# A change to a kernel

A Trainium2 kernel in raw Bass. Each change is traced through the code before it is run; then its result is given, and at the end why.

## The inputs

From the reference program:

~~~python
D_MODEL = 1024
BATCH = 1
SEQ = 256
DEPTH = 1
SB_HEADS = 8
SB_HEAD_DIM = 64
SB_WIDTH = SB_HEADS * SB_HEAD_DIM
SB_BLOCK = 128
POOL_WINDOWS = (2, 4, 8, 16)
POOL_GROUPS = 4
POOL_GROUP_DIM = 64
POOL_WIDTH = POOL_GROUPS * POOL_GROUP_DIM
GM_GROUPS = 4
GM_GROUP_DIM = 64
GM_WIDTH = GM_GROUPS * GM_GROUP_DIM
GM_CHUNK = 128
N_BRANCH = 3
D_FF = 4 * D_MODEL
RMS_EPS = 1e-6
IN_SIZES = (SB_WIDTH, SB_WIDTH, SB_WIDTH, POOL_WIDTH, GM_WIDTH, GM_WIDTH, N_BRANCH * D_MODEL)
D_IN = sum(IN_SIZES)
IN_SPLITS = tuple(int(s) for s in np.cumsum(IN_SIZES)[:-1])
DEPTH_2 = 2
N_MIXERS = 2
N_CONV_LAYERS = (DEPTH_2 + 1) // 2
N_ATTN_LAYERS = DEPTH_2 // 2
N_HEADS = 16
HEAD_DIM = D_MODEL // N_HEADS
MOBA_BLOCK = 256
MOBA_TOP_K = 3
Q_CHUNK = 64
CONV_WIDTH = 31
D_FF_2 = 4 * D_MODEL
N_MOD = 6
EPS = 1e-6
_drawn_inputs = setup_inputs
def setup_inputs(seed=0):
    out = dict(first_inputs(seed))
    for name, value in second_inputs(seed + 1).items():
        if name != "x":
            out[name + "_2"] = value
    return out
def setup_inputs(seed=0):
    import zlib
    import numpy as np
    out = dict(_drawn_inputs(seed))
    spreads = {}
    factors = {'gm_gain': 4.664,
     'b_spatial': 3.01,
     'mix_norm_g_2': 3.805,
     'conv_b_in_2': 8.0,
     'conv_dw_b_2': 8.0,
     'conv_ln_g_2': 4.692,
     'conv_ln_b_2': 8.0,
     'conv_b_out_2': 8.0,
     'attn_q_norm_g_2': 8.0,
     'attn_k_norm_g_2': 8.0}
    for name, (base, spread) in spreads.items():
        noise = np.random.default_rng([zlib.crc32(name.encode()), seed]).standard_normal(out[name].shape)
        drawn = base * np.exp(spread * noise) if base else spread * noise
        out[name] = __import__('jax').numpy.asarray(drawn.astype(out[name].dtype))
    for name, factor in factors.items():
        out[name] = (out[name] * factor).astype(out[name].dtype)
    return out
~~~

## The kernel

This version passes the check below. Parts that the changes do not touch are left out, as marked.

~~~python
from contextlib import ExitStack
import numpy as np
import concourse.bass as bass
from concourse import mybir
ALU = mybir.AluOpType
ACT = mybir.ActivationFunctionType
AX = mybir.AxisListType
F32 = mybir.dt.float32
F32R = mybir.dt.float32r
I32 = mybir.dt.int32
P = 128
SEQ = 256
TT = SEQ // P
D = 1024
KT = D // P
# ... lines 16 to 21 left out
HD = 64
# ... lines 23 to 32 left out
U_OUT = 25
U_MLP = (29, 73, 121)
U_CIN, U_COUT = 61, 69
U_QKV, U_WO = 105, 117
N_UNITS = 153
C_ID, C_ONE, C_TRI, C_M01, C_KEEP, C_NEG, C_DIST, C_END = 0, 128, 256, 384, 512, 640, 768, 1152
PARAMS = {}
# ... lines 40 to 66 left out
def build_kernel(nc, x, w_in, w_pool, pool_scale, gm_gain, w_spatial, b_spatial, w_br_sb, w_br_pool,
# ... lines 68 to 73 left out
    with ctx:
# ... lines 75 to 91 left out
        X = place("X", [P, TT, D])
# ... lines 93 to 97 left out
        modT = place("modT", [P, 96])
        cond = place("cond", [P, 16])
        stat = place("stat", [P, 352])
# ... lines 101 to 105 left out
        big = area("big", 33792)
# ... lines 107 to 109 left out
        ada_raw = ada_area("ada_raw", 0, [P, 2, 4, 512])
        ada_acc = acc_area("ada_acc", 0, [P, 512])
        row_a = row_area("row_a", 0, [P, D])
# ... lines 113 to 120 stand in the diff
        prow = big("prow", 16384, [P, 4, P])
        wsrow = big("wsrow", 18432, [P, 4, P])
        gate = big("gate", 0, [P, 6, TT, 512])
# ... lines 124 to 151 left out
        ps = ctx.enter_context(nc.psum_tensor("ps", [P, 8, 512], F32))
        ident = cst[:, C_ID:C_ID + P]
# ... lines 154 to 159 left out
        def par(name, j=0, n=1):
            at = PARAMS[name][0] + j
            return pcol[:, at:at + n]
        def sem(name):
            return ctx.enter_context(nc.semaphore(name))
# ... lines 165 to 167 left out
        used = sem("used")
# ... lines 169 to 171 left out
        ada_kept = sem("ada_kept")
# ... lines 173 to 183 left out
        pool_chain = sem("pool_chain")
        par_tr = sem("par_tr")
        par_ok = sem("par_ok")
# ... lines 187 to 192 stand in the diff
        tr_done = sem("tr_done")
        hT_hi = sem("hT_hi")
        hT_lo = sem("hT_lo")
        relu_done = sem("relu_done")
# ... lines 197 to 199 left out
        row_bc = sem("row_bc")
        row_kept = sem("row_kept")
# ... lines 202 to 223 left out
        merged = sem("merged")
# ... lines 225 to 248 left out
        ss_post = sem("ss_post")
# ... lines 250 to 260 left out
        def act_step(act, u, i=None, j=None):
            act.wait_ge(used, u + 1)
            if not isinstance(u, int) or u + RING < N_UNITS:
                split_hi(act, u + RING, slot_of(u, j))
        def dve_step(dve, u, j=None):
            if not isinstance(u, int) or u + RING < N_UNITS:
                split_lo(dve, u + RING, slot_of(u, j))
        def slot_of(u, j):
            return (u if j is None else j) % RING
        def load(sp, n, src, j=None):
# ... lines 271 to 274 left out
            sp.dma_start(dst, src).then_inc(raw_landed[slot], 16)
        def rows3(w):
            return w.rearrange("(k p) n -> p k n", p=P)
        def unit_w(pe, u, j, act_h, act_l, k0, bank, first, nk=4):
# ... lines 279 to 282 left out
            for ct in range(UNIT // nk // P):
                o = ps[:, bank + ct // 2, (ct % 2) * SEQ:(ct % 2 + 1) * SEQ]
                c = slice(ct * P, (ct + 1) * P)
                for k in range(nk):
                    mm(pe, o, wh[:, k, c], act_h[:, k0 + k], first and k == 0 and ct % 2 == 0)
                    mm(pe, o, wh[:, k, c], act_l[:, k0 + k])
                    last = mm(pe, o, wl[:, k, c], act_h[:, k0 + k])
# ... lines 290 to 296 stand in the diff
            wl = lo[:, slot].rearrange("p (k n) -> p k n", k=nk)
            parts = UNIT // nk // cols
            for tt in range(TT):
                t = slice(tt * P, (tt + 1) * P)
                for c in range(parts):
                    o = outs(tt, c)
                    n = slice(c * cols, (c + 1) * cols)
                    for k in range(nk):
# ... lines 305 to 328 stand in the diff
                if mod is not None and k % 2:
                    if k > 1:
                        act.wait_ge(hT_lo, 8 * b + k - 1)
                    nc.scalar.activation(lo_tmp[:, 1], tr_bank(k), ACT.Identity, bias=bias(k),
                                         scale=scale(k)).then_inc(hT_full, 1)
                nc.scalar.activation(hTh[:, k], tr_bank(k), ACT.Identity, bias=bias(k),
                                     scale=scale(k)).then_inc(hT_hi, 1)
        def hT_dve(dve, fill, b, scale, bias, mod=None):
            for k in range(KT):
                if k % 2 == 0:
                    dve.wait_ge(hT_hi, 8 * b + k + 2)
                if scale is None:
                    nc.vector.tensor_tensor(hTl[:, k], tr_bank(k), hTh[:, k].bitcast(F32),
                                            ALU.subtract).then_inc(hT_lo, 1)
                elif bias is None:
                    nc.vector.scalar_tensor_tensor(out=hTl[:, k], in0=tr_bank(k), scalar=scale(k),
                                                   in1=hTh[:, k].bitcast(F32), op0=ALU.mult,
                                                   op1=ALU.subtract).then_inc(hT_lo, 1)
                else:
                    if k % 2:
                        dve.wait_ge(hT_full, 4 * mod + k // 2 + 1)
                    else:
                        link(dve, nc.vector.tensor_scalar(lo_tmp[:, 0], tr_bank(k), scale(k), bias(k),
                                                          ALU.mult, ALU.add))
                    nc.vector.tensor_tensor(hTl[:, k], lo_tmp[:, k % 2], hTh[:, k].bitcast(F32),
                                            ALU.subtract).then_inc(hT_lo, 1)
        links = {"dve": 0, "act": 0, "pool": 0}
        def link(dve, ins):
            links["dve"] += 1
            ins.then_inc(dve_chain, 1)
            dve.wait_ge(dve_chain, links["dve"])
        def link_act(act, ins):
            links["act"] += 1
            ins.then_inc(act_chain, 1)
            act.wait_ge(act_chain, links["act"])
        def link_pool(pool, ins):
# ... lines 365 to 371 stand in the diff
            link(dve, nc.vector.tensor_scalar(y.bitcast(I32), y.bitcast(I32), -1.0, RSQRT_MAGIC,
                                              ALU.mult, ALU.add))
            link(dve, nc.vector.tensor_scalar(v, v, -0.5, None, ALU.mult))
            for _ in range(3):
                link(dve, nc.vector.tensor_tensor(a, y, y, ALU.mult))
                link(dve, nc.vector.tensor_tensor(a, a, v, ALU.mult))
# ... lines 378 to 445 stand in the diff
                                 skip_group_check=True)
            def first(c, u, j, chunk):
# ... lines 448 to 458 stand in the diff
                second(0, n + 2, s + 2, 2 * i + (8 * m + 1))
                if m < 2:
# ... lines 461 to 463 left out
                if m < 2:
                    ada_sum(pe, ada_loop(m, i)[1][0])
# ... lines 466 to 472 stand in the diff
                nc.scalar.activation(relu[:], ps[:, 4:6].rearrange("p b n -> p (b n)"),
                                     ACT.Relu).then_inc(relu_done, 1)
            def hi_of(par_, chunk):
                act.wait_ge(sq_done, chunk + 1)
# ... lines 477 to 482 stand in the diff
            hi_of(0, 8 * m)
            def body(u, s, js, chunk):
                for j in js:
                    if j % 4 == 1 and j < len(js) - 1:
                        act.wait_ge(used, u + (j + 1))
                        relu_of(chunk + j // 4)
                    act_step(act, u + j, j=s + j)
                    if j % 4 == 1 and j < len(js) - 1:
# ... lines 491 to 497 stand in the diff
                if free:
                    pool.wait_ge(hid_lo, chunk)
                nc.gpsimd.tensor_tensor(sqr[:], relu[:], relu[:], ALU.mult).then_inc(sq_done, 1)
# ... lines 501 to 505 left out
        ADA_MAP = [[(2, 0, 8), (3, 0, 9)], [(10, 0, 10), (11, 0, 11)], [(22, 1, 10), (23, 1, 11)]]
# ... lines 507 to 513 left out
        def ada_sum(pe, number):
            pe.wait_ge(ada_step, number * 8 + 16)
            pe.wait_ge(ada_kept, number + 1)
            for q in range(4):
                last = nc.tensor.matmul(ps[:, 6, q:q + 1], ada_acc[:, q * P:(q + 1) * P],
                                        ones[:, 0:1], start=True, stop=True)
            last.then_inc(ada_cols, 1)
        def ada_unit(dve, number, h):
            dve.wait_ge(ada_landed[h], number * 16 + 16)
            for k in range(4):
                step = number * 8 + (8 + 4 * h + k)
                w, s = ada_raw[:, h, k], cond[:, 4 * h + k:4 * h + k + 1]
                if h == 0 and k == 0:
                    ins = nc.vector.tensor_scalar(ada_acc[:], w, s, None, ALU.mult)
                else:
                    dve.wait_ge(ada_step, step)
                    ins = nc.vector.scalar_tensor_tensor(out=ada_acc[:], in0=w, scalar=s, in1=ada_acc[:],
                                                         op0=ALU.mult, op1=ALU.add)
# ... lines 532 to 542 stand in the diff
            at = bass.ds(c * 4 + 48 * layer, 4)
            nc.vector.tensor_tensor(modT[:, at], ps[:, 6, 0:4], ada_bT[:, at], ALU.add).then_inc(ada_kept, 1)
        def mlp_dve(dve, m):
            u0 = U_MLP[m]
            def lo_of(par_, chunk):
                dve.wait_ge(hid_hi, chunk + 1)
# ... lines 549 to 554 left out
            def body(u, s, js, chunk, ada):
                for j in js:
                    if ada is not None and j % 2 == 0:
                        ada_unit(dve, ada[j // 4][0], j // 2 % 2)
                    dve_step(dve, u + j, j=s + j)
                    if j % 4 == 1 and j < len(js) - 1:
                        lo_of(1 - j // 4, chunk + j // 4)
                    if ada is not None and j in (3, 7):
                        ada_keep(dve, ada[j // 7])
# ... lines 564 to 570 stand in the diff
            def first(n, j, c, h):
                load(sp, n, v1[:, 4 * h:4 * h + 4, bass.ds(c * 512, 512)], j)
            def second(n, j, c, h):
                load(sp, n, v2[:, bass.ds(c * 4, 4), h * 512:h * 512 + 512], j)
# ... lines 575 to 602 left out
        def mod_shift(layer, vec, k):
            return modT[:, (layer * 6 + vec) * 8 + k:(layer * 6 + vec) * 8 + k + 1]
        def mod_scale(layer, vec, k):
            return mod_shift(layer, vec + 1, k)
# ... lines 607 to 621 left out
        def pair(bank):
            return ps[:, bank:bank + 2]
        def row(v, n=D):
# ... lines 625 to 627 left out
        def _(sp):
# ... lines 629 to 667 left out
            for tt in range(TT):
                sp.wait_ge(x_ver, 2 * 5 + tt + 1)
                sp.dma_start(out[0, tt * P:(tt + 1) * P, :], X[:, tt]).then_inc(out_sem, 16)
            sp.wait_ge(out_sem, 32)
        @block.tensor
        def _(pe):
            pe.wait_ge(par_in, 16 * N_PAR_DMAS)
            pe.wait_ge(cst_in, 16)
            for g, (at, n) in enumerate(((0, N_MISC), (128, 96), (256, 124), (380, 124))):
                nc.tensor.transpose(ps[:, 0, at:at + n], prow[0:n, g], ident[0:n, 0:n])
# ... lines 678 to 684 stand in the diff
                unit_w(pe, 2 * c, None, hTh, hTl, 0, bank, True)
                if c == 0:
                    pe.wait_ge(hT_lo, 8)
# ... lines 688 to 727 left out
            for s in range(12):
# ... lines 729 to 745 left out
                if s == 9:
# ... lines 747 to 751 left out
                    last.then_inc(mix_done, 1)
                    pe.wait_ge(vn_ok, 1)
                    for g4 in range(4):
                        r = slice(HD * (g4 % 2), HD * (g4 % 2) + HD)
                        for tt in range(TT):
                            at = (g4 // 2) * SEQ + tt * P
                            last = mm(pe, ps[r, 6, at:at + P], gv[:, tt, g4 * HD:(g4 + 1) * HD],
                                      wsT[:, g4], True)
                    last.then_inc(mix_done, 1)
            pe.wait_ge(gate_kept, 6)
            pe.wait_ge(o_lo, 6)
            for c in range(2):
                unit_x(pe, U_BR + c, None, hidh, hidl, 0, lambda tt, _, c=c: ps[:, 2 * c + tt], True)
            pe.wait_ge(o_lo, 8)
# ... lines 766 to 801 stand in the diff
                last = mm(pe, ps[:, 4, 0:SEQ], ones, cacc[:, k], k == 0)
            last.then_inc(cs_sum, 1)
            pe.wait_ge(cs_sq, 1)
            for k in range(KT):
# ... lines 806 to 816 stand in the diff
                    pe.wait_ge(qk_kept, c - 1)
                for h in range(2):
                    unit_x(pe, U_QKV + 2 * c + h, None, hTh, hTl, 4 * h,
                           lambda tt, _: ps[:, chunk_bank(c) + tt], h == 0)
            def qk_transposes(src, first):
                pe.wait_ge(qk_n, 1 + first // 4)
                for f in range(4):
                    if first + f >= 2:
                        pe.wait_ge(qk_T, first + f - 1)
                    for k in (2 * f, 2 * f + 1):
                        for tt in range(TT):
                            at = (k % 2) * SEQ + tt * P
                            last = nc.tensor.transpose(ps[:, 6 + f % 2, at:at + P],
                                                       src[:, tt, k * P:(k + 1) * P], ident)
# ... lines 831 to 837 stand in the diff
            qk_transposes(Ks, 4)
            qkv(5)
            pe.wait_ge(row_kept, 3)
            for s in range(PAIRS + 3):
# ... lines 842 to 850 left out
                if 2 <= s < PAIRS + 2:
# ... lines 852 to 857 left out
                    for i in range(2):
                        for q in range(3):
                            c = slice(q * P, (q + 1) * P)
                            last = nc.tensor.transpose(ps[:, 2 + i, c], aS[:, k % 3, i, c], ident)
                    last.then_inc(s_tr, 1)
                if s >= 3:
                    k = s - 3
                    pe.wait_ge(s_pT, k + 1)
                    if k >= 2:
                        pe.wait_ge(hT_lo, 56 + k - 1)
                    for i in range(2):
                        r, v = slice(HD * i, HD * i + HD), slice((2 * k + i) * HD, (2 * k + i + 1) * HD)
                        mm(pe, ps[r, k % 2, 0:SEQ], Vs[:, 0, v], aT[:, k % 2, i, 0:SEQ], True)
# ... lines 871 to 878 stand in the diff
            for name, src in PAR_SRC:
                at, n = PARAMS[name]
# ... lines 881 to 884 left out
                else:
                    v = src.rearrange("a (k p) -> (a k) p", p=P)
                    act.dma_start(prow[at % P:at % P + n, at // P], v).then_inc(par_in, 16)
            act.dma_start(wsrow[:], w_spatial[0].rearrange("g t p -> t g p")).then_inc(par_in, 16)
            act.dma_start(inv[:], inv_count).then_inc(misc_in, 16)
            act.dma_start(gm_row[:], row(gm_gain[0])).then_inc(misc_in, 16)
# ... lines 891 to 942 left out
            for s in range(12):
# ... lines 944 to 955 left out
                if s % 2:
                    g = s // 2
                    nc.scalar.activation(gate[:, g], pair(chunk_bank(g)), ACT.Copy).then_inc(gate_kept, 1)
            act.wait_ge(o_val, 1)
            for k in range(2):
                nc.scalar.activation(hidh[:, 6 + k], gt[:, 0, k * SEQ:(k + 1) * SEQ], ACT.Copy).then_inc(o_hi, 1)
            act.wait_ge(mix_done, 1)
            for k in range(2):
                nc.scalar.activation(hidh[:, 4 + k], ps[:, 5, k * SEQ:(k + 1) * SEQ], ACT.Copy,
                                     scale=par("pool_scale", k)).then_inc(o_hi, 1)
            act.wait_ge(gate_kept, 6)
            for g in range(6):
                nc.scalar.activation(gate[:, g], gate[:, g], ACT.Sigmoid).then_inc(gate_sig, 1)
            for u in range(U_BR, U_OUT):
# ... lines 970 to 990 stand in the diff
                    act_step(act, U_CIN + 2 * c + h)
                for i in range(2):
                    if c >= 2:
# ... lines 994 to 999 stand in the diff
                                 cxc[:].rearrange("p k n -> p (k n)"), ACT.Square).then_inc(cs_sq, 1)
            for k in range(KT):
                act.wait_ge(cs_ln, k + 1)
                nc.scalar.activation(csg[:, k % 2, 0], cxc[:, k], ACT.Sigmoid,
# ... lines 1004 to 1015 stand in the diff
                    act_step(act, U_QKV + 2 * c + h)
                dst = (Qs, Ks, Vs)[c // 2]
                if c < 4:
                    if c:
                        act.wait_ge(qk_ss, c)
                    nc.scalar.activation(qsq[:], pair(chunk_bank(c)), ACT.Square).then_inc(qk_sq, 1)
                nc.scalar.activation(dst[:, :, (c % 2) * 512:(c % 2 + 1) * 512], pair(chunk_bank(c)),
                                     ACT.Copy).then_inc(qk_kept, 1)
            def keep_T(dst, i, first):
                for f in range(4):
                    act.wait_ge(qk_tr, first + f + 1)
                    nc.scalar.activation(dst[:, 2 * f:2 * f + 2].rearrange("p k n -> p (k n)"),
                                         ps[:, 6 + f % 2], ACT.Copy,
# ... lines 1029 to 1034 stand in the diff
            keep_T(kT2, 1, 4)
            keep_qkv(5)
            for s in range(1, PAIRS + 4):
                if s < PAIRS + 1:
                    k = s - 1
                    act.wait_ge(s_max, k + 1)
                    for j, (i, c) in enumerate(softmax_rows):
                        a = aS[:, k % 3, i, c]
                        nc.scalar.activation(a, a, ACT.Exp, scale=SCALE, bias=s_col(k, 4 + j, 1),
                                             accum_out=s_col(k, 8 + j, 1)).then_inc(s_exp, 1)
                if 2 <= s < PAIRS + 2:
# ... lines 1046 to 1048 left out
                        act.wait_ge(s_o, k - 1)
                    nc.scalar.activation(aT[:, k % 2], ps[:, 2:4, 0:384], ACT.Copy).then_inc(s_pT, 1)
                if s >= 4:
# ... lines 1052 to 1061 stand in the diff
            nc.vector.sem_inc(ada_step, 8)
            nc.vector.sem_inc(ada_kept, 1)
            dve.wait_ge(par_tr, 1)
            dve.wait_ge(cst_in, 16)
            for at, n in ((0, N_MISC), (128, 96), (256, 248)):
                link(dve, nc.vector.tensor_copy(pcol[:, at:at + n], ps[:, 0, at:at + n]))
# ... lines 1068 to 1074 stand in the diff
            link(dve, nc.vector.tensor_tensor(cond[:, 0:8], cond[:, 8:16], par("c", 0, 8), ALU.mult))
            for u in range(8):
                if u < 4:
# ... lines 1078 to 1081 left out
                if u == 3:
                    dve.wait_ge(used, 4)
                    nc.vector.tensor_copy(kT[:].rearrange("p k n -> p (k n)"),
                                          pair(2).rearrange("p b n -> p (b n)")).then_inc(kT_kept, 1)
# ... lines 1086 to 1175 left out
            for b in (1, 2):
                dve_step(dve, U_BR + b + 1)
                dve.wait_ge(used, U_BR + b + 2)
                dve.wait_ge(gate_sig, 6)
                for c in range(2):
                    g = gate[:, 2 * b + c]
                    link(dve, nc.vector.tensor_tensor(g, g, pair((4, 0)[b - 1] + 2 * c), ALU.mult))
                    ins = nc.vector.tensor_tensor(gate[:, c], gate[:, c], g, ALU.add)
                    if b == 1:
                        link(dve, ins)
                    else:
                        ins.then_inc(merged, 1)
# ... lines 1188 to 1207 stand in the diff
                for h in range(2):
                    dve_step(dve, U_CIN + 2 * c + h)
                for i in range(2):
                    dve.wait_ge(glu_sig, 2 * c + i + 1)
                    ins = nc.vector.scalar_tensor_tensor(
                        out=u_pad[:, 2 * c + i, PAD:], in0=ps[:, chunk_bank(c), i * SEQ:(i + 1) * SEQ],
                        scalar=par("conv_b_in", 2 * c + i), in1=csg[:, c % 2, i], op0=ALU.add, op1=ALU.mult)
                    ins.then_inc(u_ok, 1)
# ... lines 1216 to 1242 left out
                if k:
                    conv_out_part(dve, k - 1)
            conv_out_part(dve, KT - 1)
# ... lines 1246 to 1256 stand in the diff
                        ada_unit(dve, ADA_QKV[c][0], h)
                    dve_step(dve, U_QKV + 2 * c + h)
                if c < 4:
                    ada_keep(dve, ADA_QKV[c])
                if c < 4:
                    dve.wait_ge(qk_sq, c + 1)
                    nc.vector.tensor_reduce(stat[:, 64 + 16 * c:80 + 16 * c].rearrange("p (t h) -> p t h", t=TT),
                                            qsq[:].rearrange("p t (h d) -> p t h d", d=HD), AX.X,
                                            ALU.add).then_inc(qk_ss, 1)
# ... lines 1266 to 1279 left out
            for s in range(PAIRS + 4):
# ... lines 1281 to 1295 left out
                if 1 <= s < PAIRS + 1:
# ... lines 1297 to 1299 left out
                    for j, c in enumerate(query_tiles):
                        a = aS[:, k % 3, :, c]
                        y = s_col(k, 12 + 2 * j, 2).unsqueeze(2).broadcast_to([P, 2, c.stop - c.start])
                        ins = nc.vector.tensor_tensor(a, a, y, ALU.mult)
                        ins.then_inc(s_p, 1)
                if s >= 4:
                    k = s - 4
                    dve.wait_ge(hT_hi, 56 + k + 1)
# ... lines 1308 to 1317 stand in the diff
            nc.gpsimd.memset(pp[:, :, 0:16], 0.0)
            link_pool(pool, nc.gpsimd.memset(wpd[:], 0.0))
            nc.gpsimd.sem_inc(pad_ok, 1)
            pool.wait_ge(o_lo, 8)
            pool.dma_start(row_a[:], row(g_mix_post[0])).then_inc(row_a_in, 16)
            pool.dma_start(row_b[:], row(g_ff_post[0])).then_inc(row_b_in, 16)
            pool.dma_start(row_c[:], row(conv_b_out_2[0])).then_inc(row_c_in, 16)
            mlp_pool(pool, 0)
            pool.wait_ge(row_kept, 1)
            pool.wait_ge(row_c_in, 16)
            pool.wait_ge(tr_done, 16)
# ... lines 1329 to 1355 left out
~~~

## The check

Each version is built for the chip and then run in the instruction-level simulator with its race detector on. The run must end, and the outputs must be finite and agree with the reference within bounds. A version can fail by a data race, a semaphore race, a deadlock, NaN or inf, wrong values, a read of memory that it has not written, or a refusal by the build. The simulator fills memory that was never written with NaN and refuses most reads of bytes that still belong to an earlier tile.

## Change 1, to the kernel above

~~~diff
--- before.py
+++ after.py
@@ -113,8 +113,9 @@
         row_b = row_area("row_b", 4096, [P, D])
         row_c = row_area("row_c", 8192, [P, D])
         diag_n = big("diag_n", 0, [P, TT, P])
-        junk = big("junk", 8192, [P, D])
-        junk2 = big("junk2", 12288, [P, D])
+        junk_act = big("junk_act", 1024, [P, TT, 2, 512])
+        junk_dve = big("junk_dve", 9216, [P, 512])
+        y_tmp = big("y_tmp", 12288, [P, D])
         relu = big("relu", 16384, [P, 4 * SEQ])
         sqr = big("sqr", 20480, [P, 4 * SEQ])
         lo_tmp = big("lo_tmp", 24576, [P, 2, SEQ])
@@ -187,6 +188,8 @@
         cond_sig = sem("cond_sig")
         mod_ok = sem("mod_ok")
         x_ver = sem("x_ver")
+        x_half = sem("x_half")
+        tile0_done = sem("tile0_done")
         ss_act = sem("ss_act")
         diag_ok = sem("diag_ok")
         hT_full = sem("hT_full")
@@ -290,7 +293,7 @@
             last.then_inc(used, 1)
         def mm(pe, o, lhs, rhs, start=False):
             return nc.tensor.matmul(o, lhs, rhs, start=start, stop=False, skip_group_check=True)
-        def unit_x(pe, u, j, act_h, act_l, k0, outs, first, nk=4, cols=512):
+        def unit_x(pe, u, j, act_h, act_l, k0, outs, first, nk=4, cols=512, final=False):
             slot = slot_of(u, j)
             pe.wait_ge(lo_made, u + 1)
             wh = hi[:, slot].rearrange("p (k n) -> p k n", k=nk)
@@ -305,24 +308,22 @@
                         mm(pe, o, act_h[:, k0 + k, t], wh[:, k, n], first and k == 0)
                         mm(pe, o, act_l[:, k0 + k, t], wh[:, k, n])
                         last = mm(pe, o, act_h[:, k0 + k, t], wl[:, k, n])
+                if final and tt == 0:
+                    last.then_inc(tile0_done, 1)
             last.then_inc(used, 1)
-        def transposes(pe, fill, b, src, ready, diag=None):
-            for wait, value in ready:
-                pe.wait_ge(wait, value)
-            for f in range(4):
-                if f >= 2:
-                    pe.wait_ge(hT_lo, 8 * b + 2 * (f - 2) + 2)
-                for k in (2 * f, 2 * f + 1):
-                    for tt in range(TT):
-                        at = (k % 2) * SEQ + tt * P
-                        o = ps[:, 6 + f % 2, at:at + P]
-                        if diag is None:
-                            last = nc.tensor.transpose(o, src(tt, k), ident)
-                        else:
-                            last = nc.tensor.matmul(o, src(tt, k), diag[:, tt], start=True, stop=True)
-                last.then_inc(tr_done, 1)
+        def transposes(pe, src, ready, diag=None):
+            for tt in range(TT):
+                pe.wait_ge(*ready[tt])
+                for k in range(KT):
+                    o = tr_bank(k)[:, tt * P:(tt + 1) * P]
+                    if diag is None:
+                        last = nc.tensor.transpose(o, src(tt, k), ident)
+                    else:
+                        last = nc.tensor.matmul(o, src(tt, k), diag[:, tt], start=True, stop=True)
+                    if tt == TT - 1 and k % 2:
+                        last.then_inc(tr_done, 1)
         def tr_bank(k):
-            return ps[:, 6 + (k // 2) % 2, (k % 2) * SEQ:(k % 2 + 1) * SEQ]
+            return ps[:, 4 + k // 2, (k % 2) * SEQ:(k % 2 + 1) * SEQ]
         def hT_act(act, fill, b, scale, bias, mod=None):
             for k in range(KT):
                 act.wait_ge(tr_done, 4 * fill + k // 2 + 1)
@@ -365,7 +366,10 @@
             links["pool"] += 1
             ins.then_inc(pool_chain, 1)
             pool.wait_ge(pool_chain, links["pool"])
-        def rsqrt(dve, y, ss, v, a, n):
+        def rsqrt(dve, y, ss, v, a, n, ss2=None):
+            if ss2 is not None:
+                link(dve, nc.vector.tensor_tensor(v, ss, ss2, ALU.add))
+                ss = v
             link(dve, nc.vector.tensor_scalar(v, ss, 1.0 / n, EPS, ALU.mult, ALU.add))
             link(dve, nc.vector.tensor_scalar(y.bitcast(I32), v.bitcast(I32), 1, None,
                                               ALU.logical_shift_right))
@@ -378,68 +382,131 @@
                 link(dve, nc.vector.scalar_tensor_tensor(out=y, in0=a, scalar=1.5, in1=y, op0=ALU.add,
                                                          op1=ALU.mult))
         N_SS, N_Y, N_A, N_V = stat[:, 0:2], stat[:, 8:10], stat[:, 16:18], stat[:, 24:26]
+        def halves(t, tt):
+            return t[:, tt, 0:512], t[:, tt, 512:D]
+        def ss_col(post, c, tt=0, n=1):
+            at = 4 * post + 2 * c + tt
+            return stat[:, at:at + n]
+        def rstd_col(post, tt=0, n=1):
+            at = 8 + 2 * post + tt
+            return stat[:, at:at + n]
+        def rstd(dve, post, tt=0, n=1):
+            at = 2 * post + tt
+            rsqrt(dve, rstd_col(post, tt, n), ss_col(post, 0, tt, n), stat[:, 24 + at:24 + at + n],
+                  stat[:, 16 + at:16 + at + n], D, ss_col(post, 1, tt, n))
         def norm_act(act, norm, fill, b, free, scale, bias, mod=None):
+            def square_x(tt, c):
+                nc.scalar.activation(junk_act[:, tt, c], halves(X, tt)[c], ACT.Square,
+                                     accum_out=ss_col(0, c, tt)).then_inc(ss_act, 1)
             if norm == 0:
                 act.wait_ge(x_in, 16)
-            else:
-                act.wait_ge(x_ver, 2 * norm)
-            nc.scalar.activation(junk[:], X[:, 0], ACT.Square, accum_out=stat[:, 0:1]).then_inc(ss_act, 1)
+            elif norm > 2:
+                act.wait_ge(x_half, 2 * (norm - 2))
+                square_x(0, 0)
+                square_x(1, 0)
+                act.wait_ge(x_ver, 2 * norm - 1)
+                square_x(0, 1)
+            if norm <= 2:
+                if norm:
+                    act.wait_ge(x_ver, 2 * norm - 1)
+                square_x(0, 0)
+                square_x(0, 1)
+                if norm:
+                    act.wait_ge(x_ver, 2 * norm)
+                square_x(1, 0)
             if free:
                 act.wait_ge(used, free)
             hT_act(act, fill, b, scale, bias, mod)
-        def norm_dve(dve, norm, fill, b, scale, bias, mod=None):
+        def diagonal(dve, tt):
+            nc.vector.tensor_scalar(diag_n[:, tt], ident, rstd_col(0, tt), None,
+                                    ALU.mult).then_inc(diag_ok, 1)
+        def square_last(dve):
+            x = halves(X, 1)[1]
+            link(dve, nc.vector.scalar_tensor_tensor(out=junk_dve[:], in0=x, scalar=1.0, in1=x, op0=ALU.mult,
+                                                     op1=ALU.mult, accum_out=ss_col(0, 1, 1)))
+        def norm_dve(dve, norm):
             if norm == 0:
                 dve.wait_ge(x_in, 16)
             else:
                 dve.wait_ge(x_ver, 2 * norm)
-            link(dve, nc.vector.scalar_tensor_tensor(out=junk2[:], in0=X[:, 1], scalar=1.0, in1=X[:, 1],
-                                                     op0=ALU.mult, op1=ALU.mult, accum_out=stat[:, 1:2]))
-            dve.wait_ge(ss_act, norm + 1)
-            rsqrt(dve, N_Y, N_SS, N_V, N_A, D)
+            square_last(dve)
+            dve.wait_ge(ss_act, 3 * norm + 3)
+            rstd(dve, 0, 0, TT)
             for tt in range(TT):
-                nc.vector.tensor_scalar(diag_n[:, tt], ident, stat[:, 8 + tt:9 + tt], None,
-                                        ALU.mult).then_inc(diag_ok, 1)
-            hT_dve(dve, fill, b, scale, bias, mod)
+                diagonal(dve, tt)
         def dve_inc(s, n=1):
             nc.vector.sem_inc(s, n)
-        def norm_pe(pe, norm, fill, b):
-            transposes(pe, fill, b, lambda tt, k: X[:, tt, k * P:(k + 1) * P],
-                       [(diag_ok, 2 * norm + 2)], diag_n)
+        def norm_pe(pe, norm):
+            transposes(pe, lambda tt, k: X[:, tt, k * P:(k + 1) * P],
+                       [(diag_ok, 2 * norm + 1 + tt) for tt in range(TT)], diag_n)
         def y_bank(tt, c):
             return ps[:, 2 * tt + c]
-        def y_full(tt):
-            return ps[:, 2 * tt:2 * tt + 2].rearrange("p b n -> p (b n)")
-        y_tmp = (junk2, sqr)
-        def post_act(act, which, done):
-            act.wait_ge(used, done)
-            for tt in range(TT):
-                nc.scalar.activation((junk, junk2)[tt][:], y_full(tt), ACT.Square,
-                                     accum_out=stat[:, tt:tt + 1]).then_inc(ss_post, 1)
-        def post_dve(dve, which, row):
-            dve.wait_ge(ss_post, 2 * which + 2)
-            rsqrt(dve, N_Y, N_SS, N_V, N_A, D)
-            for tt in range(TT):
-                link(dve, nc.vector.scalar_tensor_tensor(out=y_tmp[tt][:], in0=y_full(tt),
-                                                         scalar=stat[:, 8 + tt:9 + tt], in1=row[:],
-                                                         op0=ALU.mult, op1=ALU.mult))
-                add_x(dve, tt, y_tmp[tt])
-        def add_x(dve, tt, y):
-            ins = nc.vector.tensor_tensor(X[:, tt], X[:, tt], y[:], ALU.add)
-            ins.then_inc(x_ver, 1)
-        def gated_dve(dve, done, row):
-            dve.wait_ge(used, done)
-            for tt in range(TT):
-                link(dve, nc.vector.tensor_tensor(y_tmp[tt][:], y_full(tt), row[:], ALU.mult))
-                add_x(dve, tt, y_tmp[tt])
+        def y_half(tt, c):
+            return halves((y_tmp, sqr)[tt][:].unsqueeze(1), 0)[c]
+        def y_ready(eng, which, last, tt, c):
+            if c == 0:
+                eng.wait_ge(used, last)
+            elif tt == 0:
+                eng.wait_ge(tile0_done, which + 1)
+            else:
+                eng.wait_ge(used, last + 1)
+        QUARTERS = ((0, 0), (1, 0), (0, 1), (1, 1))
+        def post_act(act, which, last):
+            for tt, c in QUARTERS:
+                y_ready(act, which, last, tt, c)
+                nc.scalar.activation(junk_act[:, tt, c], y_bank(tt, c), ACT.Square,
+                                     accum_out=ss_col(1, c, tt)).then_inc(ss_post, 1)
+        def post_dve(dve, which, last, row):
+            for q, (tt, c) in enumerate(QUARTERS):
+                dve.wait_ge(ss_post, 4 * which + q + 1)
+                y_ready(dve, which, last, tt, c)
+                link(dve, nc.vector.tensor_tensor(y_half(tt, c), y_bank(tt, c), row[:, 512 * c:512 * c + 512],
+                                                  ALU.mult))
+                if c:
+                    rstd(dve, 1, tt)
+                    nc.vector.scalar_tensor_tensor(out=X[:, tt], in0=(y_tmp, sqr)[tt][:],
+                                                   scalar=rstd_col(1, tt), in1=X[:, tt], op0=ALU.mult,
+                                                   op1=ALU.add).then_inc(x_ver, 1)
+        def gated_dve(dve, which, last, row, norm=True):
+            for tt, c in QUARTERS:
+                y_ready(dve, which, last, tt, c)
+                y, x = y_half(tt, c), halves(X, tt)[c]
+                link(dve, nc.vector.tensor_tensor(y, y_bank(tt, c), row[:, 512 * c:512 * c + 512], ALU.mult))
+                ins = nc.vector.tensor_tensor(x, x, y, ALU.add)
+                if c == 0:
+                    ins.then_inc(x_half, 1)
+                    dve.wait_ge(x_half, 2 * (which - 2) + tt + 1)
+                    continue
+                ins.then_inc(x_ver, 1)
+                if norm:
+                    if tt:
+                        dve.wait_ge(x_ver, 2 * which + 2)
+                        square_last(dve)
+                    else:
+                        dve.wait_ge(ss_act, 3 * which + 6)
+                    rstd(dve, 0, tt)
+                    diagonal(dve, tt)
+        def gate_row(pe, layer, i):
+            pe.wait_ge(ada_kept, (10, 12, 18, 24)[2 * layer + i] + 1)
+            for k in range(KT):
+                m = layer * 48 + (2, 5)[i] * 8 + k
+                last = nc.tensor.matmul(ps[:, 6 + k // 4, (k % 4) * P:(k % 4 + 1) * P],
+                                        modT[:, m:m + 1].broadcast_to([P, P]), ident,
+                                        start=True, stop=True)
+            last.then_inc(row_bc, 1)
+        def keep_row(act, layer, i):
+            act.wait_ge(row_bc, 2 * layer + i + 1)
+            nc.scalar.activation((row_a, row_b)[i][:], pair(6).rearrange("p b n -> p (b n)"),
+                                 ACT.Copy).then_inc(row_kept, 1)
         def hid(t, c):
             return t[:, 4 * (c % 2):4 * (c % 2) + 4]
         def mlp_pe(pe, m):
             u0 = U_MLP[m]
             pe.wait_ge(hT_lo, 8 * (2, 5, 8)[m] + 4)
-            if m:
-                pe.wait_ge(row_kept, 2 * m)
             unit_w(pe, u0, None, hTh, hTl, 0, 4, True)
             pe.wait_ge(hT_lo, 8 * (2, 5, 8)[m] + 8)
+            if m:
+                gate_row(pe, m - 1, 1)
             unit_w(pe, u0 + 1, None, hTh, hTl, 4, 4, False)
             for b in range(4):
                 nc.tensor.matmul(ps[:, b, 0:2], zero_r[:], zero_r[:, 0:2], start=True, stop=False,
@@ -448,11 +515,13 @@
                 pe.wait_ge(relu_done, chunk)
                 unit_w(pe, u, j, hTh, hTl, 0, 4, True)
                 unit_w(pe, u + 1, j + 1, hTh, hTl, 4, 4, False)
-            def second(par_, u, j, chunk):
+            def second(par_, u, j, chunk, final=False):
                 pe.wait_ge(hid_lo, chunk)
                 for h in range(2):
                     unit_x(pe, u + h, j + h, hid(hidh, par_), hid(hidl, par_), 0,
-                           lambda tt, c, h=h: y_bank(tt, h), False)
+                           lambda tt, c, h=h: y_bank(tt, h), False, final=final and h == 1)
+            if m:
+                pe.wait_ge(row_kept, 2 * m)
             with nc.tensor.Fori(0, 3, 1) as i:
                 n, s = 8 * i + (u0 + 2), u0 + 2
                 first(1, n, s, 2 * i + (8 * m + 1))
@@ -466,7 +535,7 @@
             n = u0 + 26
             first(7, n, n, 8 * m + 7)
             second(0, n + 2, n + 2, 8 * m + 7)
-            second(1, n + 4, n + 4, 8 * m + 8)
+            second(1, n + 4, n + 4, 8 * m + 8, True)
         def mlp_act(act, m):
             u0 = U_MLP[m]
             def relu_of(chunk):
@@ -477,6 +546,8 @@
                 nc.scalar.activation(hid(hidh, par_).rearrange("p k n -> p (k n)"), sqr[:],
                                      ACT.Copy).then_inc(hid_hi, 1)
             act_step(act, u0)
+            if m:
+                keep_row(act, m - 1, 1)
             act.wait_ge(used, u0 + 2)
             relu_of(8 * m)
             act_step(act, u0 + 1)
@@ -491,7 +562,7 @@
                         hi_of(1 - j // 4, chunk + j // 4)
             with nc.scalar.Fori(0, 3, 1) as i:
                 body(8 * i + (u0 + 2), u0 + 2, range(8), 2 * i + (8 * m + 1))
-            body(u0 + 26, u0 + 26, range(6) if m < 2 else range(3), 8 * m + 7)
+            body(u0 + 26, u0 + 26, range(4) if m < 2 else range(3), 8 * m + 7)
         def mlp_pool(pool, m):
             def square(chunk, free):
                 pool.wait_ge(relu_done, chunk + 1)
@@ -532,11 +603,11 @@
                 ins.then_inc(ada_step, 1)
         def map_dve(dve, first, m):
             for j in range(4):
-                chunk = ADA_MAP[m][j // 2]
-                ada_unit(dve, chunk[0], j % 2)
-                dve_step(dve, first + j)
+                ada_unit(dve, ADA_MAP[m][j // 2][0], j % 2)
+                if j < 2:
+                    dve_step(dve, first + j)
                 if j % 2:
-                    ada_keep(dve, chunk)
+                    ada_keep(dve, ADA_MAP[m][j // 2])
         def ada_keep(dve, chunk):
             number, layer, c = chunk
             dve.wait_ge(ada_cols, number + 1)
@@ -564,7 +635,7 @@
             with nc.vector.Fori(0, 3, 1) as i:
                 body(8 * i + (u0 + 2), u0 + 2, range(8), 2 * i + (8 * m + 1),
                      ada_loop(m, i) if m < 2 else None)
-            body(u0 + 26, u0 + 26, range(6) if m < 2 else range(3), 8 * m + 7, None)
+            body(u0 + 26, u0 + 26, range(4) if m < 2 else range(3), 8 * m + 7, None)
         def mlp_sp(sp, m, w1, w2, ada_free):
             u0 = U_MLP[m]
             v1, v2 = rows3(w1), rows3(w2)
@@ -678,7 +749,7 @@
             for g in range(4):
                 last = nc.tensor.transpose(ps[:, 1, g * P:(g + 1) * P], wsrow[:, g], ident)
             last.then_inc(par_tr, 1)
-            norm_pe(pe, 0, 0, 0)
+            norm_pe(pe, 0)
             for c, bank in ((0, 0), (1, 2)):
                 if c == 0:
                     pe.wait_ge(hT_lo, 4)
@@ -766,36 +837,29 @@
             unit_x(pe, U_BR + 2, None, hidh, hidl, 4, lambda tt, c: ps[:, 4 + 2 * c + tt], True, nk=2)
             pe.wait_ge(br_done, 2)
             unit_x(pe, U_BR + 3, None, hidh, hidl, 6, lambda tt, c: ps[:, 2 * c + tt], True, nk=2)
-            transposes(pe, 1, 1, lambda tt, k: gate[:, k // 4, tt, (k % 4) * P:(k % 4 + 1) * P],
-                       [(merged, 2)])
+            transposes(pe, lambda tt, k: gate[:, k // 4, tt, (k % 4) * P:(k % 4 + 1) * P],
+                       [(merged, 2)] * TT)
             def square(first, b, m, whole=False):
                 for c in range(2):
                     for h in range(2):
                         if c == 0:
                             pe.wait_ge(hT_lo, 8 * b + (8 if whole else 4 * h + 4))
                         unit_x(pe, first + 2 * c + h, None, hTh, hTl, 4 * h,
-                               lambda tt, _, c=c: y_bank(tt, c), h == 0)
-                    ada_sum(pe, ADA_MAP[m][c][0])
+                               lambda tt, _, c=c: y_bank(tt, c), h == 0, final=c == 1 and h == 1)
+                    if h == 1 - c:
+                        ada_sum(pe, ADA_MAP[m][c][0])
             square(U_OUT, 1, 0)
-            norm_pe(pe, 1, 2, 2)
+            norm_pe(pe, 1)
             mlp_pe(pe, 0)
-            def gate_row(layer, i):
-                pe.wait_ge(relu_done, 8 * layer + 8)
-                pe.wait_ge(ada_kept, (10, 12, 18, 24)[2 * layer + i] + 1)
-                for k in range(KT):
-                    m = layer * 48 + (2, 5)[i] * 8 + k
-                    last = nc.tensor.matmul(ps[:, 4 + k // 4, (k % 4) * P:(k % 4 + 1) * P],
-                                            modT[:, m:m + 1].broadcast_to([P, P]), ident,
-                                            start=True, stop=True)
-                last.then_inc(row_bc, 1)
-            gate_row(0, 0)
-            norm_pe(pe, 2, 3, 3)
+            norm_pe(pe, 2)
             pe.wait_ge(hT_lo, 32)
             for c in range(4):
                 if c >= 2:
                     pe.wait_ge(u_ok, 2 * (c - 1))
                 for h in range(2):
                     unit_w(pe, U_CIN + 2 * c + h, None, hTh, hTl, 0, chunk_bank(c) + h, True, nk=8)
+                if c == 0:
+                    gate_row(pe, 0, 0)
             pe.wait_ge(conv_ok, 1)
             pe.wait_ge(row_kept, 1)
             for k in range(KT):
@@ -806,11 +870,9 @@
                 last = mm(pe, ps[:, 5, 0:SEQ], ones, cacc[:, k], k == 0)
             last.then_inc(cs_sum, 1)
             square(U_COUT, 4, 1)
-            norm_pe(pe, 3, 4, 5)
-            gate_row(0, 1)
+            norm_pe(pe, 3)
             mlp_pe(pe, 1)
-            gate_row(1, 0)
-            norm_pe(pe, 4, 5, 6)
+            norm_pe(pe, 4)
             pe.wait_ge(hT_lo, 56)
             def qkv(c):
                 if c >= 2:
@@ -831,7 +893,12 @@
                     last.then_inc(qk_tr, 1)
             for c in range(4):
                 qkv(c)
+                if c == 1:
+                    pe.wait_ge(row_kept, 3)
                 ada_sum(pe, ADA_QKV[c][0])
+                if c == 0:
+                    pe.wait_ge(ada_kept, 18 + 2)
+                    gate_row(pe, 1, 0)
             pe.wait_ge(ada_kept, 22 + 1)
             qk_transposes(Qs, 0)
             qkv(4)
@@ -871,8 +938,7 @@
                         last = mm(pe, ps[r, k % 2, P:SEQ], Vs[:, 1, v], aT[:, k % 2, i, SEQ:384])
                     last.then_inc(s_o, 1)
             square(U_WO, 7, 2, True)
-            norm_pe(pe, 5, 6, 8)
-            gate_row(1, 1)
+            norm_pe(pe, 5)
             mlp_pe(pe, 2)
         @block.scalar
         def _(act):
@@ -970,21 +1036,20 @@
                 act_step(act, u)
             act.wait_ge(used, U_BR)
             hT_act(act, 1, 1, lambda k: 1.0, lambda k: 0.0)
-            for u in range(U_OUT, U_OUT + 4):
+            for u in range(U_OUT, U_OUT + 2):
                 act_step(act, u)
-            post_act(act, 0, U_OUT + 4)
+            post_act(act, 0, U_OUT + 3)
             norm_act(act, 1, 2, 2, U_OUT + 4, lambda k: par("g_ff_pre", k), lambda k: 0.0)
+            for u in range(U_OUT + 2, U_OUT + 4):
+                act_step(act, u)
             mlp_act(act, 0)
-            post_act(act, 1, U_MLP[0] + 32)
-            def keep_row(layer, i):
-                act.wait_ge(row_bc, 2 * layer + i + 1)
-                nc.scalar.activation((row_a, row_b)[i][:], pair(4).rearrange("p b n -> p (b n)"),
-                                     ACT.Copy).then_inc(row_kept, 1)
+            post_act(act, 1, U_MLP[0] + 31)
             def mod_norm(norm, fill, b, free, layer, vec):
                 act.wait_ge(mod_ok, norm - 1)
                 norm_act(act, norm, fill, b, free, lambda k: mod_scale(layer, vec, k),
                          lambda k: mod_shift(layer, vec, k), mod=norm - 2)
-            keep_row(0, 0)
+                for u in (free - 2, free - 1):
+                    act_step(act, u)
             mod_norm(2, 3, 3, U_CIN, 0, 0)
             for c in range(4):
                 for h in range(2):
@@ -994,6 +1059,8 @@
                         act.wait_ge(u_ok, 2 * (c - 2) + i + 1)
                     nc.scalar.activation(csg[:, c % 2, i], ps[:, chunk_bank(c) + 1, i * SEQ:(i + 1) * SEQ],
                                          ACT.Sigmoid, bias=par("conv_b_in", 8 + 2 * c + i)).then_inc(glu_sig, 1)
+                if c == 0:
+                    keep_row(act, 0, 0)
             act.wait_ge(cs_xc, 1)
             act.wait_ge(cs_sum, 1)
             nc.scalar.activation(cacc[:].rearrange("p k n -> p (k n)"),
@@ -1004,12 +1071,10 @@
                                      bias=par("conv_ln_b", k)).then_inc(cs_sig, 1)
                 act.wait_ge(cs_y, k + 1)
                 nc.scalar.activation(hTh[:, k], cxc[:, k], ACT.Copy).then_inc(hT_hi, 1)
-            for u in range(U_COUT, U_COUT + 4):
+            for u in range(U_COUT, U_COUT + 2):
                 act_step(act, u)
             mod_norm(3, 4, 5, U_COUT + 4, 0, 3)
-            keep_row(0, 1)
             mlp_act(act, 1)
-            keep_row(1, 0)
             mod_norm(4, 5, 6, U_QKV, 1, 0)
             def keep_qkv(c):
                 for h in range(2):
@@ -1029,6 +1094,8 @@
                                          scale=qk_gain[:, i:i + 1]).then_inc(qk_T, 1)
             for c in range(4):
                 keep_qkv(c)
+                if c == 0:
+                    keep_row(act, 1, 0)
             act.wait_ge(qk_gain_in, 64)
             keep_T(qT2, 0, 0)
             keep_qkv(4)
@@ -1052,10 +1119,9 @@
                     k = s - 4
                     act.wait_ge(s_o, k + 1)
                     nc.scalar.activation(hTh[:, k], ps[:, k % 2, 0:SEQ], ACT.Copy).then_inc(hT_hi, 1)
-            for u in range(U_WO, U_WO + 4):
+            for u in range(U_WO, U_WO + 2):
                 act_step(act, u)
             mod_norm(5, 6, 8, U_WO + 4, 1, 3)
-            keep_row(1, 1)
             mlp_act(act, 2)
         @block.vector
         def _(dve):
@@ -1068,7 +1134,8 @@
             for g in range(4):
                 link(dve, nc.vector.tensor_tensor(wsT[:, g], ps[:, 1, g * P:(g + 1) * P], keep, ALU.mult))
             dve_inc(par_ok)
-            norm_dve(dve, 0, 0, 0, lambda k: par("g_mix_pre", k), None)
+            norm_dve(dve, 0)
+            hT_dve(dve, 0, 0, lambda k: par("g_mix_pre", k), None)
             for n in range(RING):
                 split_lo(dve, n, n)
             dve.wait_ge(cond_sig, 1)
@@ -1188,20 +1255,28 @@
             hT_dve(dve, 1, 1, None, None)
             map_dve(dve, U_OUT, 0)
             dve.wait_ge(row_a_in, 16)
-            post_dve(dve, 0, row_a)
-            norm_dve(dve, 1, 2, 2, lambda k: par("g_ff_pre", k), None)
+            post_dve(dve, 0, U_OUT + 3, row_a)
+            norm_dve(dve, 1)
+            hT_dve(dve, 2, 2, lambda k: par("g_ff_pre", k), None)
+            for u in range(U_OUT + 2, U_OUT + 4):
+                dve_step(dve, u)
             mlp_dve(dve, 0)
             dve.wait_ge(row_b_in, 16)
-            post_dve(dve, 1, row_b)
-            def mod_norm(norm, fill, b, layer, vec):
+            def mod_scales(layer, vec):
                 sc = (layer * 6 + vec + 1) * 8
                 g = par("mix_g" if vec == 0 else "mlp_g", 8 * layer, 8)
                 link(dve, nc.vector.scalar_tensor_tensor(out=modT[:, sc:sc + 8], in0=modT[:, sc:sc + 8],
                                                          scalar=1.0, in1=g, op0=ALU.add, op1=ALU.mult))
                 dve_inc(mod_ok)
-                norm_dve(dve, norm, fill, b, lambda k: mod_scale(layer, vec, k),
-                         lambda k: mod_shift(layer, vec, k), mod=norm - 2)
-            mod_norm(2, 3, 3, 0, 0)
+            def mod_hT(fill, b, layer, vec, last):
+                hT_dve(dve, fill, b, lambda k: mod_scale(layer, vec, k),
+                       lambda k: mod_shift(layer, vec, k), mod=fill - 3)
+                for u in (last - 1, last):
+                    dve_step(dve, u)
+            mod_scales(0, 0)
+            post_dve(dve, 1, U_MLP[0] + 31, row_b)
+            norm_dve(dve, 2)
+            mod_hT(3, 3, 0, 0, U_MLP[0] + 31)
             dve.wait_ge(tr_done, 16)
             link(dve, nc.vector.memset(u_pad[:, :, 0:PAD], 0.0))
             for c in range(4):
@@ -1246,11 +1321,14 @@
             map_dve(dve, U_COUT, 1)
             dve.wait_ge(pool_x, 1)
             dve.wait_ge(row_kept, 1)
-            gated_dve(dve, U_COUT + 4, row_a)
-            mod_norm(3, 4, 5, 0, 3)
+            mod_scales(0, 3)
+            gated_dve(dve, 2, U_COUT + 3, row_a)
+            mod_hT(4, 5, 0, 3, U_COUT + 3)
             mlp_dve(dve, 1)
-            gated_dve(dve, U_MLP[1] + 32, row_b)
-            mod_norm(4, 5, 6, 1, 0)
+            mod_scales(1, 0)
+            dve.wait_ge(row_kept, 2)
+            gated_dve(dve, 3, U_MLP[1] + 31, row_b)
+            mod_hT(5, 6, 1, 0, U_MLP[1] + 31)
             for c in range(6):
                 for h in range(2):
                     if c < 4:
@@ -1308,10 +1386,13 @@
                     nc.vector.tensor_tensor(hTl[:, k], ps[:, k % 2, 0:SEQ], hTh[:, k].bitcast(F32),
                                             ALU.subtract).then_inc(hT_lo, 1)
             map_dve(dve, U_WO, 2)
-            gated_dve(dve, U_WO + 4, row_a)
-            mod_norm(5, 6, 8, 1, 3)
+            mod_scales(1, 3)
+            dve.wait_ge(row_kept, 3)
+            gated_dve(dve, 4, U_WO + 3, row_a)
+            mod_hT(6, 8, 1, 3, U_WO + 3)
             mlp_dve(dve, 2)
-            gated_dve(dve, U_MLP[2] + 32, row_b)
+            dve.wait_ge(row_kept, 4)
+            gated_dve(dve, 5, U_MLP[2] + 31, row_b, norm=False)
         @block.gpsimd
         def _(pool):
             nc.gpsimd.memset(zero_r[:].bitcast(F32), 0.0)
~~~

### Trace

1. Hunks, in order.
- `big` gains `junk_act` [P,2,2,512] at 1024, `junk_dve` at 9216, `y_tmp` at 12288.
- New semaphores `x_half`, `tile0_done`; `unit_x` gains `final`.
- `transposes` loops tile-outer; `tr_bank` covers banks 4–7; the `hT_lo` waits go.
- `rsqrt` gains `ss2`; norm, post and gated routines work in quarters; `gate_row`/`keep_row` move to banks 6–7.
- `mlp_pe`, `mlp_act`, `map_dve`, `mlp_dve`: row hand-off moved, last two weight splits deferred.
- `square` guards `ada_sum` with `if h == 1 - c`.
- Call sites on the three engines follow.

2. Does the new guard in `square` skip an `ada_sum`? The lines are:
```
for c in range(2):
    for h in range(2):
        ... unit_x(...)
    if h == 1 - c:
        ada_sum(pe, ADA_MAP[m][c][0])
```
The `if` has 20 spaces, the same as `for h in range(2):`, and replaces an `ada_sum` line at that depth. It runs after the inner loop, with `h` = 1. For c = 0, `1 == 1` holds and `ada_sum` is emitted. For c = 1, `1 == 0` fails and nothing is emitted. With `ADA_MAP[0] = [(2,0,8),(3,0,9)]`, `square(U_OUT, 1, 0)` sums number 2 and never number 3. Numbers 11 and 23 are dropped the same way for m = 1, 2.

3. Who waits on the dropped sum? `ada_sum` ends in `last.then_inc(ada_cols, 1)`, and `ada_keep` begins `dve.wait_ge(ada_cols, number + 1)`. In the passing version every number gets one sum, so `ada_cols` equals number + 1 after it. `map_dve(dve, U_OUT, 0)` by hand:
- j = 0: `ada_unit(2, 0)`, `dve_step(25)`.
- j = 1: `ada_unit(2, 1)`, `dve_step(26)`, `ada_keep((2,0,8))` needs `ada_cols` ≥ 3, given by `ada_sum(2)` after unit 26. `ada_kept` goes from 3 to 4 (initial `sem_inc` of 1, then numbers 0, 1, 2).
- j = 2: `ada_unit(3, 0)`.
- j = 3: `ada_unit(3, 1)`, `ada_keep((3,0,9))` needs `ada_cols` ≥ 4.

`ada_cols` stands at 3. No hunk adds another `ada_sum` for number 3; the only other changed call is in the `qkv` loop, for numbers of `ADA_QKV`.

4. Can TensorE supply the fourth increment later? After `square` it runs `norm_pe(pe, 1)`, whose first line is `pe.wait_ge(diag_ok, 3)` (2·1 + 1 + 0). `diag_ok` is 2 after norm 0. The third increment is `diagonal(dve, 0)` in `norm_dve(dve, 1)`, which VectorE reaches only after `map_dve` and `post_dve`. The Trainium skill, "PSUM — Partial Sum Buffer", states that the VectorE queue is strict FIFO, so VectorE cannot pass its wait on `ada_cols`. The next printed `ada_sum` is inside the loop of `mlp_pe(pe, 0)`, behind `norm_pe`; it would also need `ada_kept` ≥ 5 if its number is 4 (`ada_loop` is left out). ScalarE and GpSimd have no printed increment of `ada_cols`. TensorE waits for VectorE and VectorE for TensorE: a cycle on every schedule.

5. What runs before the cycle must be checked for an earlier fault. Space: `junk_act` is 2·2·512·4 = 8192 bytes, 1024–9215; `junk_dve` 9216–11263; `y_tmp` 12288–16383; `diag_n` 0–1023; `prow` starts at 16384. All are disjoint and inside 33792.

6. Norm 0. ScalarE waits `x_in` ≥ 16 and squares (0,0), (0,1), (1,0) into `stat` columns 0, 2, 1, raising `ss_act` to 3. VectorE `square_last` writes column 3, waits `ss_act` ≥ 3, then `rstd(dve,0,0,2)` adds columns 0:2 and 2:4 into 24:26, with a `link` after the add. The result sits in 8:10, read by `diagonal`. All four columns are written before the add reads them.

7. Fill 0 transposes. k = 0..7 map to banks 4,4,5,5,6,6,7,7. In the tt = 1 pass `tr_done` rises after k = 1, 3, 5, 7. `hT_act` reads bank 4 + k//2 after `tr_done` ≥ k//2 + 1, when TensorE has moved on to the next bank. Each bank is used once per fill, so the removed `hT_lo` wait has no reuse to guard. VectorE reads a bank after `hT_hi` ≥ k + 2, past both ScalarE reads. The parameter transposes use banks 0 and 1. The following units wait `hT_lo` ≥ 4 and 8 and write banks 0 and 2. This closes on the per-bank `tr_done` count.

8. Fill 1 transposes now write banks 4 and 5 as well as 6 and 7. Unit `U_BR + 2` wrote banks 4–7, read by VectorE as `pair(4)` and `pair(6)` for b = 1, each under `link`. Both `merged` increments come in b = 2, after those linked reads, and TensorE waits `merged` ≥ 2. The overwrite is ordered.

9. `square(U_OUT, 1, 0)`. Unit 25 waits `hT_lo` ≥ 12, unit 26 waits ≥ 16, so `ada_sum(2)` writes bank 6 after all VectorE reads of fill 1. Banks 0–3 were last read for b = 2; those multiplies are linked ahead of the `merged` increments. Unit 28 has `final` true: `tile0_done` rises after tile 0, `used` after tile 1, on different matmuls. Units 27 and 28 need `lo_made` ≥ 28 and 29; their splits are issued at step u − `RING`; `RING` is left out, and for any value of 2 or more these splits precede the blocked point.

10. `post_act(act, 0, 28)` runs while VectorE is held. Quarter (0,0) reads bank 0 and (1,0) bank 2 after `used` ≥ 28, while unit 28 writes banks 1 and 3. Quarter (0,1) reads bank 1 after `tile0_done` ≥ 1; (1,1) reads bank 3 after `used` ≥ 29. No bank is shared in time. Its `junk_act` writes overlay `gate` bytes 1024–9215; the last readers are the fill 1 transposes and the VectorE merges, both ahead of `used` ≥ 28. ScalarE then stops at `x_ver` ≥ 1 in `norm_act`, which only `post_dve` raises.

11. Build legality of new operands. `y_half` slices an `unsqueeze(1)` view back to [P,512]. The multiplies in `post_dve` and `gated_dve` take one PSUM input and one SBUF input. `gate_row` writes 128 columns per matmul in banks 6–7. GpSimd gets no new operand. No printed line asks for something the hardware rules forbid.

12. Later places, never reached. `gated_dve(dve, 2, …)`: `x_half` targets 1, 2 match `norm_act` norm 3 waiting 2; `ss_act` ≥ 12 matches 3·4. `tile0_done` counts six finals (three `square`, three `mlp_pe`) against `which + 1` = 1..6. `square(U_COUT, 4, 1)` and `square(U_WO, 7, 2, True)` repeat the fault of step 2.

13. Weighing. The missing `ada_sum(3)` leaves `ada_cols` at 3 against a wait for 4, and TensorE blocks on `diag_ok` ≥ 3 behind it. This is certain on every schedule. Steps 5–11 found no race, unwritten read or illegal operand ahead of it. The run should stop in `map_dve(dve, U_OUT, 0)` with TensorE, VectorE and ScalarE all waiting: a deadlock is forecast.

Verdict before the run: it deadlocks (chance of passing: 2 in 100).

### Result

The version deadlocked.

~~~text
DeadlockException: Deadlock detected!
simulate(): machine quiescent with 48 timeline(s) still parked — deadlock:
  core 0 I-1754: parked on SemWait { wait: SyncWait { sync_type: semaphore, id: 132, ant_name: Some("diag_ok"), wait_mode: sem_ge_imm, wait_value: Some(3), wait_reg: None }, receive_overhead_ns: 29 }
  core 0 I-5274: parked on SemWait { wait: SyncWait { sync_type: semaphore, id: 128, ant_name: Some("x_ver"), wait_mode: sem_ge_imm, wait_value: Some(1), wait_reg: None }, receive_overhead_ns: 8 }
[cut]
~~~

## Trying a fix

Steps 2 to 4 found it: `diag_ok` at 3 is TensorE's wait in `norm_pe(pe, 1)`, `x_ver` at 1 is ScalarE's in `norm_act`. The message is cut before any `ada_cols` line. Indenting the guard into the `h` loop restores numbers 3, 11 and 23.

~~~diff
--- before.py
+++ after.py
@@ -847,6 +847,6 @@
                         unit_x(pe, first + 2 * c + h, None, hTh, hTl, 4 * h,
                                lambda tt, _, c=c: y_bank(tt, c), h == 0, final=c == 1 and h == 1)
-                    if h == 1 - c:
-                        ada_sum(pe, ADA_MAP[m][c][0])
+                        if h == 1 - c:
+                            ada_sum(pe, ADA_MAP[m][c][0])
             square(U_OUT, 1, 0)
             norm_pe(pe, 1)
~~~

Inside the loop the guard holds at (c, h) = (0, 1) and (1, 0), so each `square` emits two sums. Number 3 is summed between units 27 and 28, needs `ada_kept` at 4, which number 2 supplies, and raises `ada_cols` to 4. Bank 6 is free until `norm_pe`, which waits behind VectorE's `ada_keep`. One call repairs all three uses. The remaining risk is a hidden fault in the quarter-wise norms, the moved gate rows or left-out areas overlapping `junk_act`; the printed counts agree. Chance of passing: 86 in 100.

The patched version passed the check.

The run confirms that the new indentation breaks the cycle and that the check finds no fault behind it; the patched version was not run on a chip. The patch cures the fault: it restores a missing sum at each of the three `square` calls, adds no wait beyond those of `ada_sum`, and gives up no part of the change. No other printed place needs it. The other hunks ran only together, so none is proven alone.

## Why change 1 failed

The rule comes from the code: `ada_keep` waits `ada_cols` ≥ `number + 1`, so each number needs its own `ada_sum`. Before the change `square` called it unguarded, once per c, and that protected these lines.

A chip would hang too (not run): the Trainium skill, "Debugging Trainium Hangs", lists unsatisfiable semaphore waits as a cause of hangs.

The trace in hindsight. Step 2 decided it by reading the indentation; steps 3 and 4 followed the counts to the cycle.

Step 3 is false in "the only other changed call is in the `qkv` loop": `ada_sum(pe, ADA_QKV[c][0])` is unchanged, and only its neighbours are new. Step 10 is false in "which only `post_dve` raises": `gated_dve` also increments `x_ver`; `post_dve` gives the first printed increment. Step 7 is incomplete in "write banks 0 and 2": `unit_w` writes `ps[:, bank + ct // 2, ...]`, and the copy into `kT` reads `pair(2)`, so the units fill banks 0 to 3. None of these is a bank of the fill, so its conclusion stands.

Step 3 assumed the left-out sums for numbers 0 and 1; steps 4 and 9 rested on left-out `ada_loop` and `RING`. ScalarE's wait in `norm_act` comes after `post_act`, so `used` had reached 29, which settles step 9's doubt about `RING` for units 27 and 28. The skips of numbers 11 and 23 (steps 2 and 12) do not occur in the patched version.

To carry over. When a change puts a guard on a call that increments a semaphore, check the guard's indentation against the loop whose variable it tests, and evaluate it for every trip. Then recount the increments against each wait on that semaphore.
